# A change to a kernel

A Trainium2 kernel in raw Bass for eight cores. Each change is traced through the code before it is run; then its result is given, and at the end why.

## The inputs

From the reference program:

~~~python
D_MODEL = 2048
BATCH = 4
SEQ = 2048
DEPTH = 1
DEC_BATCH = 128
DEC_SEQ = 8
N_META = 16
SSD_HEADS = 32
SSD_HEAD_DIM = 64
SSD_D_INNER = SSD_HEADS * SSD_HEAD_DIM
SSD_GROUPS = 2
SSD_STATE = 128
SSD_CONV = 4
SSD_CONV_DIM = SSD_D_INNER + 2 * SSD_GROUPS * SSD_STATE
ML_HEADS = 8
ML_QK_DIM = 128
ML_V_DIM = 256
ML_D_INNER = ML_HEADS * ML_V_DIM
MIX_WIDTH = SSD_D_INNER + ML_D_INNER
D_FF = 5632
FFN_CONV = 3
CHUNK = 128
EPS = 1e-6
IN_SIZES = [SSD_D_INNER,
            SSD_CONV_DIM,
            SSD_HEADS,
            ML_HEADS * ML_QK_DIM,
            ML_HEADS * ML_QK_DIM,
            ML_D_INNER,
            ML_HEADS,
            ML_HEADS,
            ML_D_INNER]
IN_COLS = int(sum(IN_SIZES))
IN_SPLITS = [int(s) for s in np.cumsum(IN_SIZES)[:-1]]
def setup_inputs(seed: int = 0) -> dict:
    key = jax.random.key(seed)
    ks = jax.random.split(key, 32)
    f32 = jnp.float32
    nrm = lambda kk, shape, s: jax.random.normal(kk, shape, f32) * s
    dt0 = jnp.exp(jax.random.uniform(ks[16], (DEPTH, SSD_HEADS), f32, math.log(1e-3), math.log(1e-1)))
    return {
        "x_prompt": nrm(ks[0], (BATCH, SEQ, D_MODEL), 1.0),
        "x_sample": nrm(ks[1], (DEC_BATCH, DEC_SEQ, D_MODEL), 1.0),
        "state_ssd_conv": nrm(ks[2], (DEPTH, DEC_BATCH, SSD_CONV - 1, SSD_CONV_DIM), 1.0),
        "state_ssd": nrm(ks[3], (DEPTH, DEC_BATCH, SSD_HEADS, SSD_HEAD_DIM, SSD_STATE), 0.1),
        "state_mlstm_C": nrm(ks[4], (DEPTH, DEC_BATCH, ML_HEADS, ML_QK_DIM, ML_V_DIM), 0.1),
        "state_mlstm_n": jnp.abs(nrm(ks[5], (DEPTH, DEC_BATCH, ML_HEADS, ML_QK_DIM), 0.5)),
        "state_mlstm_m": nrm(ks[6], (DEPTH, DEC_BATCH, ML_HEADS), 0.5),
        "state_ffn_conv": nrm(ks[7], (DEPTH, DEC_BATCH, FFN_CONV - 1, 2 * D_FF), 1.0),
        "meta_tokens": nrm(ks[8], (N_META, D_MODEL), 1.0),
        "norm1_w": 1.0 + nrm(ks[9], (DEPTH, D_MODEL), 0.02),
        "w_in": nrm(ks[10], (DEPTH, D_MODEL, IN_COLS), D_MODEL ** -0.5),
        "ssd_conv_w": nrm(ks[11], (DEPTH, SSD_CONV, SSD_CONV_DIM), SSD_CONV ** -0.5),
        "ssd_conv_b": nrm(ks[12], (DEPTH, SSD_CONV_DIM), 0.02),
        "ssd_dt_bias": dt0 + jnp.log(-jnp.expm1(-dt0)),
        "ssd_A_log": jnp.log(jax.random.uniform(ks[13], (DEPTH, SSD_HEADS), f32, 1.0, 16.0)),
        "ssd_D": 1.0 + nrm(ks[14], (DEPTH, SSD_HEADS), 0.02),
        "ssd_norm_w": 1.0 + nrm(ks[15], (DEPTH, SSD_D_INNER), 0.02),
        "ml_i_bias": nrm(ks[17], (DEPTH, ML_HEADS), 0.1) - 1.0,
        "ml_f_bias": jax.random.uniform(ks[18], (DEPTH, ML_HEADS), f32, 3.0, 6.0),
        "ml_norm_w": 1.0 + nrm(ks[19], (DEPTH, ML_D_INNER), 0.02),
        "w_out": nrm(ks[20], (DEPTH, MIX_WIDTH, D_MODEL), MIX_WIDTH ** -0.5),
        "norm2_w": 1.0 + nrm(ks[21], (DEPTH, D_MODEL), 0.02),
        "w_up": nrm(ks[22], (DEPTH, D_MODEL, 2 * D_FF), D_MODEL ** -0.5),
        "ffn_conv_w": nrm(ks[23], (DEPTH, FFN_CONV, 2 * D_FF), FFN_CONV ** -0.5),
        "ffn_conv_b": nrm(ks[24], (DEPTH, 2 * D_FF), 0.02),
        "w_down": nrm(ks[25], (DEPTH, D_FF, D_MODEL), D_FF ** -0.5),
        "final_norm_w": 1.0 + nrm(ks[26], (D_MODEL,), 0.02),
    }
~~~

## The kernel

This version passes the check below. Parts that the changes do not touch are left out, as marked.

~~~python
import contextlib
import numpy as np
import concourse.bass as bass
import concourse.mybir as mybir
from concourse.bass_utils import run_bass_kernel_spmd
F32 = mybir.dt.float32
BF16 = mybir.dt.bfloat16
AF = mybir.ActivationFunctionType
ALU = mybir.AluOpType
AX = mybir.AxisListType
D = 2048
KC = 16
# ... lines 13 to 15 left out
EPS = 1e-6
# ... lines 17 to 19 left out
CF, LF = 9, 114
# ... lines 21 to 26 left out
LT = [LF] * 9 + [128]
# ... lines 28 to 64 left out
for n_, (name_, _) in enumerate(UNITS):
# ... lines 66 to 69 left out
    def __init__(self, at, by=1):
        self.at = at
# ... lines 72 to 103 left out
    st = []
# ... lines 105 to 119 left out
ORDER = [9] + list(range(9))
PREVC = {c: p for p, c in zip(ORDER, ORDER[1:])}
# ... lines 122 to 125 left out
QKV_STEPS = merge([("qk", n, h) for n in range(QK_SEGS) for h in range(2)] + halves("v", 40), QKV_SIDE)
O_STEPS = merge(halves("o", 40),
                [("ml", 9), ("cl", 0), ("cl", 1), ("kt", 9), ("kq", 9, 0), ("kq", 9, 1), ("sn0",), ("mp", 0, 0), ("mp", 0, 1)] +
# ... lines 129 to 138 stand in the diff
def build_nc(at):
    nc = bass.Bass("TRN2", target_bir_lowering=False)
    def din(name, shape, dt=F32):
# ... lines 142 to 161 left out
    with es:
        es.enter_context(nc.allow_non_contiguous_dma(reason="small strided state layouts"))
        def sb(name, shape, dt=F32):
            return es.enter_context(nc.sbuf_tensor(name, list(shape), dt))
        PS = es.enter_context(nc.psum_tensor("ps", [128, 4096], F32))
        def bank(i, n=1):
            return PS[:, i * 512:(i + n) * 512]
        def bankb(i):
            return PS[:, i * 512:(i + 1) * 512].bitcast(BF16)
# ... lines 171 to 177 stand in the diff
        rden = sb("rden", [128, 4, 8]); rsm = sb("rsm", [128, 2])
        AB = 197120
        arena = sb("arena", [128, AB // 2], BF16)
        def vb(off, n):
            assert off % 4 == 0 and off + 2 * n <= AB, (off, n)
            return arena[:, off // 2:off // 2 + n]
# ... lines 184 to 188 left out
        sel2, selT = cf[:, CF_SEL:CF_SEL + 16], cf[0:16, CF_SELT:CF_SELT + 128]
        identb, neg0, neg2 = cb[:, CB_ID:CB_ID + 128], cb[:, CB_N0:CB_N0 + 128], cb[:, CB_N2:CB_N2 + 128]
        onesb, sel2b, sel3 = cb[:, CB_ONE:CB_ONE + 1], cb[:, CB_SEL2:CB_SEL2 + 16], cb[:, CB_SEL3:CB_SEL3 + 32]
# ... lines 192 to 202 left out
        GT0 = R3 + 46160
# ... lines 204 to 208 left out
        sk = vf(GT0 + 7040, 80).rearrange("p (c h) -> p c h", c=10)
        thr = vf(GT0 + 7360, 80).rearrange("p (c h) -> p c h", c=10)
        decm = vf(GT0 + 7680, 72).rearrange("p (c h) -> p c h", c=9)
# ... lines 212 to 214 left out
        Sst, Sb, Cst = vf(SB0, 2048), vb(SB0 + 8192, 2048), vf(SB0 + 12288, 2048)
        WK = SB0 + 20480
# ... lines 217 to 249 left out
        o_ = [WK]
        def f4(n):
            v = vf(o_[0], n)
            o_[0] += 4 * n
            return v
        def f2(n):
            v = vb(o_[0], n)
            o_[0] += 2 * n
            return v
# ... lines 259 to 269 left out
        o_[0] = zst_base
# ... lines 271 to 274 left out
        etmp = [f4(512) for _ in range(2)]
        dtmp = vf(et_off, 1024)
        MT = [f2(512) for _ in range(2)]
        zs = f4(2048)
        snw = f4(2048)
        ybf = xtail
        assert o_[0] <= END, (o_[0], END)
# ... lines 282 to 293 stand in the diff
        CSb2 = vf(o_[0], 2048)
        v_c = [f2(2048), v_c1]
        yml = f2(2048)
        ml_base = o_[0]
        mnw = f4(2048)
        ob = [f4(512) for _ in range(5)]
        qm = [vb(R3 + 36928 + 4608 + 2048 * i, 1024).rearrange("p (h t) -> p h t", h=8) for i in range(2)]
        CSb = [f4(2048), f4(2048), CSb2]
        ks = [vb(SB0 + 4096, 1024), vb(SB0 + 10240, 1024)]
        assert o_[0] <= END, (o_[0], END)
# ... lines 304 to 310 stand in the diff
        hm = [vf(R3 + 36928 + 4616 * j, T) for j in range(16)]
        sq2, acc2 = vf(R3 + 36928 + 4616 * 16, T), vf(R3 + 36928 + 4616 * 17, T)
        xn2 = ygM
        gT = vb(R3, 44 * TY).rearrange("p (k t) -> p k t", k=44)
# ... lines 315 to 326 left out
        s_pe = sem("pe_done"); s_act = sem("act_done"); s_dve = sem("dve_done"); s_pool = sem("pool_done")
# ... lines 328 to 344 left out
        n_SSi, n_SSo, n_CSi, n_CSo = ([[Count(at, 16) for _ in range(2)] for _ in range(3)] for _ in range(4))
        n_zst, n_ob = ([Count(at, 16) for _ in range(n)] for n in (4, 5))
        n_qk, n_og = ([Count(at, 16) for _ in range(2)] for _ in range(2))
        n_hm, n_hmo, n_h2 = ([Count(at, 16) for _ in range(4)] for _ in range(3))
        def h64(ap):
            return ap.rearrange("p (h q) -> p h q", q=64)
        def chunk(c):
# ... lines 352 to 357 stand in the diff
            return LX[i - 9], xnT[:, :, OX[i - 9]:OX[i - 9] + LX[i - 9]]
        def xin_v(i):
            L = nm_src(i)[0]
# ... lines 361 to 365 left out
        def pe_prog(e):
# ... lines 367 to 582 left out
            for st in QKV_STEPS:
# ... lines 584 to 615 left out
                elif st[0] == "bt":
                    c = st[1]
                    L, off, _, _ = chunk(c)
                    if c != 9:
# ... lines 620 to 623 left out
                        e.wait_ge(s_act, at["exp", PREVC[c], 7])
# ... lines 625 to 627 left out
                elif st[0] == "yi":
                    c, hf = st[1:]
                    L, off, _, _ = chunk(c)
                    if hf == 0:
                        e.wait_ge(s_dve, at["yadd", PREVC[c], 1])
# ... lines 633 to 639 left out
                elif st[0] == "b":
                    c, hq = st[1:]
                    L, off, neg, _ = chunk(c)
# ... lines 643 to 696 left out
            def kq(c, hf, b):
                L, _, _, _ = chunk(c)
# ... lines 699 to 701 left out
                m.then_inc(s_pe, pe("kq", c, hf))
            def kt(c):
# ... lines 704 to 706 left out
                m.then_inc(s_pe, pe("kt", c))
            for st in O_STEPS:
# ... lines 709 to 716 left out
                elif st[0] == "kt":
                    e.wait_ge(s_qk[1], at["qk_in", 9])
                    kt(9)
                elif st[0] == "kq":
                    kq(9, st[2], 2 + st[2])
# ... lines 722 to 734 stand in the diff
                    if i == 0:
                        e.wait_ge(s_dve, at["qmks", q])
                    if i % 2 == 0:
                        e.wait_ge(s_act, at["Cscs", q, hf])
                        for h in range(4 * hf, 4 * hf + 4):
                            e.matmul(bank(2 + h // 2)[:, (h % 2) * 256:(h % 2) * 256 + 256], lhsT=qm[q % 2][:, h, :], rhs=Csc[hf][:, (h % 4) * 256:(h % 4) * 256 + 256],
                                     start=False, stop=q == 15 and h % 2 == 1)
                            m = e.matmul(bank(6)[:, h:h + 1], lhsT=qm[q % 2][:, h, :], rhs=nscs[:, q, h:h + 1], start=False, stop=q == 15 and h == 7)
                        m.then_inc(s_pe, pe("nums", q, hf))
# ... lines 744 to 753 left out
            for st in P1_STEPS:
# ... lines 755 to 767 left out
                        m.then_inc(s_pe, pe("p1", n))
                        if sg == 2:
                            at["w_used", ("p", j)] = pe.n
# ... lines 771 to 792 stand in the diff
                    L = LT[c]
                    e.wait_ge(s_dve, at["WT", c, hf])
                    e.wait_ge(s_act, at["Csc", c, hf])
# ... lines 796 to 813 stand in the diff
                    L = LT[c]
                    if i:
                        e.wait_ge(s_dve, at["C_add", c, i - 1])
                    elif c:
# ... lines 818 to 824 stand in the diff
            e.wait_ge(s_dve, at["C_add", 8, 3])
            e.wait_ge(s_dve, at["yml", 8, 1])
            for j in range(16):
                if j >= 2:
                    e.wait_ge(s_dve, at["hm", j - 2])
                chan_block("p", 16 + j, 0, ygM, SEG_T, 3 * (j % 2), ("p2", j))
# ... lines 831 to 836 left out
            for j in range(44):
                for gv in range(2):
                    b0 = 3 * ((gv + 1) % 2)
# ... lines 840 to 848 left out
            for j in range(16):
                b0 = 3 * (j % 2)
                if j >= 2:
                    e.wait_ge(s_dve, at["h2", j - 2])
                for kc in range(44):
# ... lines 854 to 859 left out
                    if i % 16 == 15:
                        m.then_inc(s_pe, pe("w_used", ("dn", i // 16)))
# ... lines 862 to 868 left out
        def act_prog(e):
            def own():
                e.wait_ge(s_act, act.n)
            def nm_sq(i):
# ... lines 873 to 878 left out
                e.activation(out=sq_v(i), in_=xin_v(i), func=AF.Square).then_inc(s_act, act("nm_sq", i))
            def nm_rt(i):
# ... lines 881 to 885 left out
                e.activation(out=rbt[i % 2][:, 0:L], in_=bank(b)[:, 0:L], func=AF.Sqrt, bias=EPS).then_inc(s_act, act("nm_rt", i))
            def soft(tag, g, L, n):
# ... lines 888 to 890 left out
                e.activation(out=g["T1"][0:L, 0:n], in_=g["T1"][0:L, 0:n], func=AF.Ln, bias=1.0).then_inc(s_act, act("l1", tag))
# ... lines 892 to 903 left out
            for blk in range(19):
                if blk < 18:
# ... lines 906 to 909 left out
                    e.activation(out=cbufP[i][:, 3:3 + PT], in_=bank(3 * i, 3)[:, 0:PT], func=AF.Copy).then_inc(s_act, act("pconv_in", blk))
                    own()
                    e.activation(out=caccP[i][:, 0:PT], in_=cbufP[i][:, 3:3 + PT], func=AF.Identity, bias=cbi[:, blk:blk + 1], scale=cw[:, blk, 3:4]).then_inc(s_act, act("ptap", blk))
# ... lines 913 to 916 left out
            for st in PK_STEPS:
                if st[0] == "pxt":
# ... lines 919 to 922 left out
                    e.activation(out=x_tokp[0:LP, hf * 1024:hf * 1024 + 1024], in_=bankb(6)[0:LP, :], func=AF.Copy).then_inc(s_act, act("px_tok", c, hf))
                elif st[0] == "pbt":
# ... lines 925 to 928 left out
                    e.activation(out=B_tokp[0:LP, :], in_=bankb(6)[0:LP, 0:256], func=AF.Copy).then_inc(s_act, act("pB_tok", c))
            e.wait_ge(s_pe, at["psu", 8])
            e.wait_ge(s_dve, at["kst", 17])
            e.activation(out=Sst, in_=bank(2, 4), func=AF.Copy).then_inc(s_act, act())
            own()
            e.activation(out=Sb, in_=Sst, func=AF.Copy).then_inc(s_act, act("S_pre"))
            at["Sb", 0, 0] = at["Sb", 0, 1] = act.n
            def C_pre(cbk):
                e.wait_ge(s_pe, at["pC", 9 * cbk + 8])
                e.activation(out=Cst[:, cbk * 512:cbk * 512 + 512], in_=bank(6 + cbk % 2), func=AF.Copy).then_inc(s_act, act("C_pre", cbk))
            for st in PV_STEPS:
# ... lines 940 to 943 left out
                else:
# ... lines 945 to 948 left out
                    e.activation(out=vst[n % 3][0:LP, :], in_=bank(n % 2)[0:LP, :], func=AF.Copy).then_inc(s_act, act("vst", n))
# ... lines 950 to 955 left out
            for tag, g, L, cs, NC in (("f", gF, LF, slice(0, 9), 9), ("s", gS, 128, slice(9, 10), 1)):
# ... lines 957 to 960 left out
                e.activation(out=ecum[0:L, cs, :], in_=Wv[0:L, :, 0:32], func=AF.Exp).then_inc(s_act, act())
# ... lines 962 to 977 left out
            for blk in range(21):
                if blk < 20:
# ... lines 980 to 990 left out
                    e.activation(out=cacc[i][:, 0:CW1 - 3], in_=cb_[:, 3:CW1], func=AF.Identity, bias=cbi[:, blk:blk + 1], scale=cw[:, blk, 3:4]).then_inc(s_act, act("tap", blk))
# ... lines 992 to 998 left out
            def x_tok_ev(c, hf, b):
                L = LT[c]
                e.wait_ge(s_pe, at["xt", c, hf])
                if c != 9 and hf == 0:
                    e.wait_ge(s_pe, at["py", PREVC[c], 7])
                    e.wait_ge(s_dve, at["dadd", PREVC[c]])
                    e.wait_ge(s_dve, at["xtail", PREVC[c]])
                e.activation(out=x_tok[0:L, hf * 1024:hf * 1024 + 1024], in_=bankb(b)[0:L, :], func=AF.Copy).then_inc(s_act, act("x_tok", c, hf))
            def B_tok_ev(c, b):
# ... lines 1008 to 1013 left out
                e.activation(out=B_tok[0:L, :], in_=bankb(b)[0:L, 0:256], func=AF.Copy).then_inc(s_act, act("B_tok", c))
            own()
            for st in Z_STEPS:
# ... lines 1017 to 1032 left out
                elif st[0] == "sp":
# ... lines 1034 to 1037 left out
                    e.activation(out=Sbs[hf], in_=SS[q % 3][:, hf * 1024:hf * 1024 + 1024], func=AF.Copy).then_inc(s_act, act("Sbs", q, hf))
# ... lines 1039 to 1043 left out
            for st in QKV_STEPS:
                if st[0] in ("qk", "v"):
# ... lines 1046 to 1052 left out
                    if st[0] == "qk":
                        w_ = QKSEG[n % 3][1]
                        e.activation(out=qst[m % 3][:, 0:w_], in_=bank(n % 3)[:, 0:w_], func=AF.Copy).then_inc(s_act, act("qk_ev", n))
                    else:
                        L = LT[n % 10]
                        e.activation(out=qst[m % 3][0:L, :], in_=bank(n % 3)[0:L, :], func=AF.Copy).then_inc(s_act, act("v_ev", n))
                elif st[0] == "xt":
                    x_tok_ev(st[1], st[2], 7)
                elif st[0] == "bt":
                    c = st[1]
                    L = LT[c]
                    if c != 9:
                        B_tok_ev(c, 7)
                        e.wait_ge(s_dve, at["mt", PREVC[c], 7])
                    e.wait_ge(s_pe, at["CB", c])
                    e.activation(out=CBs[0:L, :, 0:L], in_=bank(3)[0:L, 0:256].rearrange("p (g t) -> p g t", g=2)[:, :, 0:L], func=AF.Copy).then_inc(s_act, act("CB_sb", c))
# ... lines 1069 to 1077 left out
                elif st[0] == "su" and st[1] < 8:
# ... lines 1079 to 1081 left out
                    e.activation(out=Sb[:, hf * 1024:hf * 1024 + 1024], in_=Sst[:, hf * 1024:hf * 1024 + 1024], func=AF.Copy).then_inc(s_act, act("Sb", c + 1, hf))
                elif st[0] == "g":
# ... lines 1084 to 1087 left out
                    e.activation(out=zs[0:L, :], in_=y[0:L, :], func=AF.Square, accum_out=ssqS[0:L, c:c + 1]).then_inc(s_act, act())
                    own()
                    if c != 9:
                        e.wait_ge(s_dve, at["ybf", PREVC[c]])
                    e.activation(out=rsm[0:L, 0:1], in_=ssqS[0:L, c:c + 1], func=AF.Sqrt, bias=EPS, scale=1.0 / D).then_inc(s_act, act("ssqS", c))
                elif st[0] == "yt":
# ... lines 1094 to 1096 left out
                    e.activation(out=ygS[:, hf * 8:hf * 8 + 8, off:off + L], in_=bankb(7).rearrange("p (j t) -> p j t", j=8)[:, :, 0:L], func=AF.Copy).then_inc(s_act, act("ygT", c, hf))
# ... lines 1098 to 1102 left out
            for st in O_STEPS:
                if st[0] == "o":
# ... lines 1105 to 1111 left out
                    e.activation(out=ob[n % 5][0:L, :], in_=bank(n % 2)[0:L, :], func=AF.Tanh, scale=0.5).then_inc(s_act, act("o_ev", n))
                    if n >= 2:
                        og_store(n - 2)
                elif st[0] == "mp":
                    q, hf = st[1:]
                    e.wait_ge(s_CSi[q % 3][hf], at["CS_in", q, hf])
                    if q:
                        e.wait_ge(s_pe, at["nums", q - 1, hf])
                    else:
                        e.wait_ge(s_dve, at["nnew"])
                    for j in range(4):
                        h = 4 * hf + j
                        m = e.activation(out=Csc[hf][:, j * 256:j * 256 + 256], in_=CSb[q % 3][:, h * 256:h * 256 + 256], func=AF.Copy, scale=decms[:, h, q:q + 1])
                    m.then_inc(s_act, act("Cscs", q, hf))
            og_store(38)
# ... lines 1127 to 1140 stand in the diff
                for hf in range(2):
                    e.wait_ge(s_CSo[i][hf], at["CS_out", (15, 13, 14)[i], hf])
            for st in P1_STEPS:
                if st[0] == "sfin":
                    e.wait_ge(s_pe, at["nums", 15, 1])
# ... lines 1146 to 1157 stand in the diff
                    sq_heads(c, hf, 4)
                    rt_heads(c, hf)
                elif st[0] in ("yn", "sy"):
                    c, hf = (9, st[1]) if st[0] == "sy" else st[1:]
                    L, off = LT[c], OT[c]
                    e.wait_ge(s_pe, at["yn", c, hf])
                    e.activation(out=ygM[:, hf * 8:hf * 8 + 8, off:off + L], in_=bankb(7).rearrange("p (j t) -> p j t", j=8)[:, :, 0:L], func=AF.Copy).then_inc(s_act, act("ygM", c, hf))
            for j in range(16):
# ... lines 1166 to 1168 left out
                e.activation(out=sq2, in_=hm[j], func=AF.Square).then_inc(s_act, act("sq2", j))
            e.wait_ge(s_pe, at["n2"])
            e.activation(out=acc2, in_=bank(0, 3)[:, 0:T], func=AF.Sqrt, bias=EPS).then_inc(s_act, act("r2"))
# ... lines 1172 to 1174 left out
            for j in range(44):
                for gv in range(2):
# ... lines 1177 to 1184 left out
                    e.activation(out=cb_[:, 0:FT], in_=ps[:, 0:FT], func=AF.Copy).then_inc(s_act, act())
                    e.activation(out=cbs[:, :, 2:10], in_=pss, func=AF.Copy).then_inc(s_act, act())
                    e.wait_ge(s_fh[(j // 4) % 3], at["fh_in", j // 4])
                    e.activation(out=cbs[:, :, 0:2], in_=fhv, func=AF.Copy).then_inc(s_act, act())
                    e.activation(out=pff[:, jj, :], in_=ps[:, FT - 2:FT], func=AF.Copy).then_inc(s_act, act())
                    own()
                    e.activation(out=fhv, in_=pss[:, :, 6:8], func=AF.Copy).then_inc(s_act, act("up_in", j, gv))
                    e.activation(out=ac[:, 0:CW2 - 2], in_=cb_[:, 2:CW2], func=AF.Identity, bias=fbi[:, jj:jj + 1], scale=fw[:, jj, 2:3]).then_inc(s_act, act("ftap", j, gv))
                e.wait_ge(s_dve, at["fconv", j, 0])
                e.activation(out=caf[0][:, 0:CW2 - 2], in_=caf[0][:, 0:CW2 - 2], func=AF.Silu).then_inc(s_act, act("g_silu", j))
            for j in range(16):
                for si, (o, n) in enumerate(SEG_Y):
# ... lines 1197 to 1199 left out
                    e.activation(out=sqf, in_=h2[j][:, o:o + n], func=AF.Square).then_inc(s_act, act("sqf", j, si))
            for si, (o, n) in enumerate(SEG_Y):
                e.wait_ge(s_pe, at["nf", si])
                e.activation(out=accf[:, o:o + n], in_=bank(si)[:, 0:n], func=AF.Sqrt, bias=EPS).then_inc(s_act, act("rf", si))
        def dve_prog(e):
            def own():
                e.wait_ge(s_dve, dve.n)
            def tt(out, a, b, op, *ev):
                return e.tensor_tensor(out=out, in0=a, in1=b, op=op).then_inc(s_dve, dve(*ev))
            def stt(out, a, s, b, op0, op1, *ev):
                return e.scalar_tensor_tensor(out=out, in0=a, scalar=s, in1=b, op0=op0, op1=op1).then_inc(s_dve, dve(*ev))
            def copy(out, a, *ev):
                return e.tensor_copy(out=out, in_=a).then_inc(s_dve, dve(*ev))
            def recip(out, a, *ev):
                return e.reciprocal(out=out, in_=a).then_inc(s_dve, dve(*ev))
            def nm(i):
# ... lines 1216 to 1218 left out
                if i >= 9:
                    if i >= 11:
                        e.wait_ge(s_pe, at["nm_ps", i - 2])
                    e.tensor_reduce(out=sst[i % 2][:, 0:L], in_=sq_v(i).rearrange("p k t -> p t k"), axis=AX.X, op=ALU.add).then_inc(s_dve, dve("nm_red", i))
# ... lines 1223 to 1284 left out
            e.tensor_scalar(out=gP["SK"][0:LP, :], in0=gP["SK"][0:LP, :], scalar1=QKS, scalar2=None, op0=ALU.mult).then_inc(s_dve, dve("sk", "p"))
# ... lines 1286 to 1327 left out
            for tag, g, L, NC in (("f", gF, LF, 9), ("s", gS, 128, 1)):
                def v3(ap, w, L=L, NC=NC):
                    return ap[0:L, 0:w * NC].rearrange("p (c h) -> p c h", c=NC)
                cs = slice(0, 9) if tag == "f" else slice(9, 10)
# ... lines 1332 to 1394 left out
            for tag, g, L, cs, NC in (("f", gF, LF, slice(0, 9), 9), ("s", gS, 128, slice(9, 10), 1)):
# ... lines 1396 to 1399 left out
                e.wait_ge(s_act, at["sk", tag])
                e.tensor_scalar(out=sk[0:L, cs, :], in0=sk[0:L, cs, :], scalar1=QKS, scalar2=None, op0=ALU.mult).then_inc(s_dve, dve("gates_done"))
# ... lines 1402 to 1411 left out
            for st in Z_STEPS:
# ... lines 1413 to 1418 left out
                elif st[0] == "sp":
                    q, hf = st[1:]
                    r = q % 2
                    if hf == 0:
# ... lines 1423 to 1428 left out
                        e.tensor_scalar(out=Bm[r], in0=B_tok[:, :], scalar1=sel2[:, q:q + 1], scalar2=None, op0=ALU.mult).then_inc(s_dve, dve("CmBm", q))
# ... lines 1430 to 1456 left out
            for st in QKV_STEPS:
# ... lines 1458 to 1470 left out
                elif st[0] == "b":
                    c, hq = st[1:]
                    L = LT[c]
                    if hq == 1 and c != 9:
                        e.wait_ge(s_pe, at["yt", PREVC[c], 1])
# ... lines 1476 to 1497 left out
                elif st[0] == "g":
# ... lines 1499 to 1504 left out
                    recip(rsm[0:L, 1:2], rsm[0:L, 0:1])
# ... lines 1506 to 1508 left out
                    else:
                        e.wait_ge(s_pe, at["su", c, 1])
                    stt(ybf[0:L, :], y[0:L, :], rsm[0:L, 1:2], snw[0:L, :], ALU.mult, ALU.mult, "ybf", c)
# ... lines 1512 to 1525 stand in the diff
                    if hf == 0:
                        continue
                    cbk, c = n // 10, n % 10
                    L = LT[c]
# ... lines 1530 to 1539 left out
                elif st[0] == "sn0":
# ... lines 1541 to 1546 left out
                    copy(nscs[:, :, :], nnew[:, :, :])
                    own()
                    tt(nnew[:, :, :], nnew[:, :, :], nupd[:, :].rearrange("p (h s) -> p s h", h=8), ALU.add, "nnew")
                elif st[0] == "mp" and st[2] == 0:
                    q, r = st[1], st[1] % 2
                    if q >= 2:
# ... lines 1553 to 1559 stand in the diff
                        e.wait_ge(s_CSi[q % 3][i // 2], at["CS_in", q, i // 2])
                    e.wait_ge(s_act, at["Cscs", q, i // 2])
                    e.wait_ge(s_pe, at["cus", q, i])
                    for j in range(2):
# ... lines 1564 to 1584 stand in the diff
                    if c != 9:
                        e.wait_ge(s_pe, at["yn", PREVC[c], 1])
                for j in range(4):
                    h = 4 * hf + j
                    stt(yml[0:L, h * 256:(h + 1) * 256], bank(b0 + j // 2)[0:L, (j % 2) * 256:(j % 2) * 256 + 256], f_[:, j:j + 1], og[c % 2][0:L, h * 256:(h + 1) * 256],
                        ALU.mult, ALU.mult, "yml", c, hf)
            for st in P1_STEPS:
                if st[0] == "p1":
# ... lines 1593 to 1596 left out
                    o, w_ = QKSEG[sg]
                    e.wait_ge(s_pe, at["p1", n])
                    e.wait_ge(s_xr[j % 3], at["xr_in", j])
# ... lines 1600 to 1640 stand in the diff
                tt(hm[j], hm[j], bank(3 * (j % 2), 3)[:, 0:T], ALU.add, "hm", j)
                e.wait_ge(s_act, at["sq2", j])
                own()
                if j == 0:
                    copy(acc2, sq2, "acc2", j)
                else:
                    tt(acc2, acc2, sq2, ALU.add, "acc2", j)
# ... lines 1648 to 1668 left out
            for j in range(16):
                e.wait_ge(s_pe, at["dn", j])
# ... lines 1671 to 1687 left out
        def pool_prog(e):
# ... lines 1689 to 1691 left out
            e.memset(ssqM[:], 0.0).then_inc(s_pool, pool("zeroed"))
# ... lines 1693 to 1697 left out
        def sp_prog(e):
# ... lines 1699 to 1748 left out
            for st in QKV_STEPS:
# ... lines 1750 to 1762 left out
                elif st[0] == "b" and st[2] == 0 and st[1] != 9:
                    e.wait_ge(s_act, at["ssqS", PREVC[st[1]]])
# ... lines 1765 to 1774 left out
            def ml_load(c):
                r = c % 2
                L, o = LT[c], OT[c]
                e.dma_start(out=qc[r][:, :, 0:L], in_=qks[0, :, :, o:o + L]).then_inc(s_qk[r], n_qk[r]())
                e.dma_start(out=kc_[r][:, :, 0:L], in_=qks[1, :, :, o:o + L]).then_inc(s_qk[r], n_qk[r]())
                for r0, r1 in cut(L):
                    e.dma_start(out=v_c[r][r0:r1, :], in_=vsp[c, r0:r1, :]).then_inc(s_qk[r], n_qk[r]("qk_in", c))
# ... lines 1782 to 1809 left out
            def xr_load(j):
                if j >= 3:
                    e.wait_ge(s_h1[j % 3], at["h1_out", j - 3])
                e.dma_start(out=h1b[j % 3], in_=xres[j]).then_inc(s_xr[j % 3], n_xr[j % 3]("xr_in", j))
            for st in P1_STEPS:
# ... lines 1815 to 1818 left out
                elif st[0] == "ml":
                    c = st[1]
                    if c == 1:
                        e.wait_ge(s_dve, at["yml", 9, 1])
                        e.wait_ge(s_pe, at["cus", 15, 3])
                    elif c:
                        e.wait_ge(s_dve, at["yml", c - 2, 1])
                        e.wait_ge(s_pe, at["cu", c - 2, 3])
                    ml_load(c)
                    og_load(c)
                elif st[0] == "p1" and st[2] and st[1] % 3 == 2:
# ... lines 1830 to 1837 stand in the diff
            e.wait_ge(s_pe, at["yn", 8, 1])
            e.wait_ge(s_pst, at["p_C"])
            for i in range(3):
                e.wait_ge(s_h1[i], at["h1_out", 15 - (15 - i) % 3])
# ... lines 1842 to 1887 left out
        for _ in range(3):
# ... lines 1889 to 1903 left out
def weight_map(w):
# ... lines 1905 to 1920 left out
    dn = chan_units(w_dn)
# ... lines 1922 to 1959 left out
    for L in lens:
# ... lines 1961 to 1994 left out
        st = {k: w[k][0, sl] for k in ("state_ssd_conv", "state_ssd", "state_mlstm_C", "state_mlstm_n", "state_mlstm_m", "state_ffn_conv")}
# ... lines 1996 to 2020 left out
~~~

## The check

Each version is built for the chip and then run in the instruction-level simulator with its race detector on. The run must end, and the outputs must be finite and agree with the reference within bounds. A version can fail by a data race, a semaphore race, a deadlock, NaN or inf, wrong values, a read of memory that it has not written, or a refusal by the build. The simulator fills memory that was never written with NaN and refuses most reads of bytes that still belong to an earlier tile.

## Change 1, to the kernel above

~~~diff
--- before.py
+++ after.py
@@ -129,10 +129,12 @@
                 [s for q in range(16) for s in ([("ms", q, 0), ("ms", q, 1)] + ([("mp", q + 1, 0)] if q < 15 else []) + [("ms", q, 2), ("ms", q, 3)] +
                                                 ([("mp", q + 1, 1)] if q < 15 else []))])
 def ml_steps(c):
-    st = [("ml", c + 1)] if c < 8 else []
-    st += [("kt", c), ("kq", c, 0), ("cd", c), ("kq", c, 1), ("nu", c, 0), ("cu", c, 0), ("cu", c, 1), ("nu", c, 1), ("cu", c, 2), ("cu", c, 3)]
+    def nxt(*st):
+        return [st] if c < 8 else []
+    st = nxt("ml", c + 1) + [("nu", c, 0), ("cu", c, 0), ("cu", c, 1)] + nxt("kt", c + 1) + [("ho", c, 0)] + nxt("cs", c + 1, 0)
+    st += [("nu", c, 1)] + nxt("kq", c + 1, 0) + [("cu", c, 2), ("cu", c, 3)] + nxt("kq", c + 1, 1) + [("ho", c, 1)] + nxt("cs", c + 1, 1)
     return st + [("yn", c, 0), ("yn", c, 1)]
-P1_SIDE = [("sfin",), ("sy", 0), ("sy", 1)]
+P1_SIDE = [("sfin",), ("cs", 0, 0), ("cs", 0, 1), ("sy", 0), ("sy", 1), ("kt", 0), ("kq", 0, 0), ("kq", 0, 1)]
 for c_ in range(9):
     P1_SIDE += ml_steps(c_)
 P1_STEPS = [("og", 9), ("ml", 0)] + merge([("p1", n, h) for n in range(48) for h in range(2)], P1_SIDE)
@@ -171,7 +173,7 @@
         cf = sb("cfs", [128, CF_N]); cb = sb("cbs", [128, CB_N], BF16); pp = sb("pps", [128, PP_N])
         gw = sb("gw", [128, KC, 48], BF16)
         halo_s = sb("halo_s", [128, 20, 16, 3]); pcv = sb("pcv", [128, 20, 3]); pff = sb("pff", [128, 88, 2])
-        nst = sb("nst", [128, 8]); nsf = sb("nsf", [128, 8]); nsc = sb("nsc", [128, 8], BF16)
+        nst = sb("nst", [128, 8]); nsf = sb("nsf", [128, 8]); nsc = sb("nsc", [128, 2, 8], BF16)
         nall = sb("nall", [128, 16, 8]); nnew = sb("nnew", [128, 16, 8]); nscs = sb("nscs", [128, 16, 8], BF16)
         mall = sb("mall", [8, 16]); mnew = sb("mnew", [8, 16])
         mrow = sb("mrow", [128, 8])[:, :]; ssqS = sb("ssqS", [128, 16]); ssqM = sb("ssqM", [128, 10, 8])
@@ -282,12 +284,12 @@
         o_[0] = R3 + 36928
         Csc = [f2(1024) for _ in range(2)]
         nupd = f4(128)
-        assert o_[0] <= GT0
+        ksal1, WT1 = vb(o_[0], 1024), vb(o_[0] + 2048, 1024)
+        assert o_[0] + 4096 <= GT0
         o_[0] = SB0
         qc = [f2(1024).rearrange("p (h t) -> p h t", h=8) for _ in range(2)]
         kc_ = [f2(1024).rearrange("p (h t) -> p h t", h=8) for _ in range(2)]
-        ksal = f2(1024)
-        WT = f2(1024)
+        ksal, WT = ([f2(1024), v] for v in (ksal1, WT1))
         assert o_[0] <= SB0 + 12288
         o_[0] = WK
         v_c1 = f2(2048)
@@ -304,7 +306,7 @@
         o_[0] = ml_base
         og = [f4(2048) for _ in range(2)]
         h1b = [f4(1154) for _ in range(3)]
-        jk = f4(256)
+        jk = [f4(256) for _ in range(4)]
         assert o_[0] <= END, (o_[0], END)
         ygS = XT
         ygM = vb(0, 16 * T).rearrange("p (b t) -> p b t", b=16)
@@ -352,6 +354,8 @@
             return LT[c], OT[c], (neg2 if c == 9 else neg0), (U2 if c == 9 else U0)
         def cut(L):
             return [(0, 112), (112, L)] if L == LF else [(0, L)]
+        def par(c):
+            return 0 if c == 9 else c % 2
         def nm_src(i):
             if i < 9:
                 return LP, xnP[:, :, LP * i:LP * i + LP]
@@ -722,13 +726,13 @@
                 elif st[0] == "sn0":
                     e.wait_ge(s_dve, at["ksal", 9])
                     for h in range(8):
-                        m = e.matmul(bank(7)[:, h * 16:h * 16 + 16], lhsT=ksal[:, h * 128:(h + 1) * 128], rhs=sel2b, start=True, stop=True)
+                        m = e.matmul(bank(7)[:, h * 16:h * 16 + 16], lhsT=ksal[0][:, h * 128:(h + 1) * 128], rhs=sel2b, start=True, stop=True)
                     m.then_inc(s_pe, pe("nups"))
                     e.wait_ge(s_dve, at["WT", 9, 1])
                     for h in range(8):
-                        e.matmul(bank(2 + h // 2)[:, (h % 2) * 256:(h % 2) * 256 + 256], lhsT=WT[:, h * 128:(h + 1) * 128], rhs=v_c[1][:, h * 256:(h + 1) * 256],
+                        e.matmul(bank(2 + h // 2)[:, (h % 2) * 256:(h % 2) * 256 + 256], lhsT=WT[0][:, h * 128:(h + 1) * 128], rhs=v_c[1][:, h * 256:(h + 1) * 256],
                                  start=h % 2 == 0, stop=False)
-                        e.matmul(bank(6)[:, h:h + 1], lhsT=WT[:, h * 128:(h + 1) * 128], rhs=onesb, start=h == 0, stop=False)
+                        e.matmul(bank(6)[:, h:h + 1], lhsT=WT[0][:, h * 128:(h + 1) * 128], rhs=onesb, start=h == 0, stop=False)
                 elif st[0] == "ms":
                     q, i = st[1:]
                     hf = i // 2
@@ -771,22 +775,27 @@
                 elif st[0] in ("sy", "yn"):
                     c, hf = (9, st[1]) if st[0] == "sy" else st[1:]
                     L = LT[c]
-                    e.wait_ge(s_dve, at["yml", c, 1])
+                    e.wait_ge(s_dve, at["yml", c, hf])
                     if hf:
                         e.wait_ge(s_act, at["ygM", c, 0])
+                    elif c == 8:
+                        e.wait_ge(s_act, at["ygM", 7, 1])
                     elif c != 9:
-                        e.wait_ge(s_dve, at["ksal", c])
+                        e.wait_ge(s_dve, at["ksal", c + 1])
                     for j in range(8):
                         m = e.transpose(bankb(7)[:, j * 128:j * 128 + L], yml[0:L, (hf * 8 + j) * 128:(hf * 8 + j) * 128 + 128], identb[0:L, 0:L])
                     m.then_inc(s_pe, pe("yn", c, hf))
                 elif st[0] == "kt":
                     c = st[1]
                     e.wait_ge(s_qk[c % 2], at["qk_in", c])
-                    e.wait_ge(s_act, at["ygM", PREVC[c], 1])
+                    if c == 1:
+                        e.wait_ge(s_dve, at["ksal", 0])
+                    else:
+                        e.wait_ge(s_act, at["ygM", c - 2 if c else 9, 1])
                     kt(c)
                 elif st[0] == "kq":
                     c, hf = st[1:]
-                    e.wait_ge(s_dve, at["WT", c, 0] if hf else at["yml", PREVC[c], 1])
+                    e.wait_ge(s_dve, at["WT", c, 0] if hf else at["WT", c - 1, 1] if c else at["yml", 9, 1])
                     kq(c, hf, 3)
                 elif st[0] == "nu":
                     c, hf = st[1:]
@@ -796,18 +805,18 @@
                     e.wait_ge(s_dve, at["nsc", c])
                     if hf:
                         e.wait_ge(s_dve, at["yml", c, 0])
-                        e.wait_ge(s_act, at["ssqM", c, 0])
                     else:
+                        e.wait_ge(s_dve, at["yml", PREVC[c], 1])
                         e.wait_ge(s_dve, at["ksal", c])
                         for h in range(8):
-                            e.matmul(bank(6)[:, 8 + h:9 + h], lhsT=ksal[0:L, h * 128:(h + 1) * 128], rhs=onesb[0:L, :], start=True, stop=True)
+                            e.matmul(bank(6)[:, 8 + h:9 + h], lhsT=ksal[par(c)][0:L, h * 128:(h + 1) * 128], rhs=onesb[0:L, :], start=True, stop=True)
                     for j in range(4):
                         h = 4 * hf + j
                         np_ = bank(4 + j // 2)[0:L, (j % 2) * 256:(j % 2) * 256 + 256]
-                        e.matmul(np_, lhsT=WT[0:L, h * L:h * L + L], rhs=v_c[c % 2][0:L, h * 256:(h + 1) * 256], start=j % 2 == 0, stop=False)
+                        e.matmul(np_, lhsT=WT[par(c)][0:L, h * L:h * L + L], rhs=v_c[c % 2][0:L, h * 256:(h + 1) * 256], start=j % 2 == 0, stop=False)
                         e.matmul(np_, lhsT=qc[c % 2][:, h, 0:L], rhs=Csc[hf][:, j * 256:j * 256 + 256], start=False, stop=j % 2 == 1)
-                        e.matmul(bank(6)[0:L, h:h + 1], lhsT=WT[0:L, h * L:h * L + L], rhs=onesb[0:L, :], start=True, stop=False)
-                        m = e.matmul(bank(6)[0:L, h:h + 1], lhsT=qc[c % 2][:, h, 0:L], rhs=nsc[:, h:h + 1], start=False, stop=True)
+                        e.matmul(bank(6)[0:L, h:h + 1], lhsT=WT[par(c)][0:L, h * L:h * L + L], rhs=onesb[0:L, :], start=True, stop=False)
+                        m = e.matmul(bank(6)[0:L, h:h + 1], lhsT=qc[c % 2][:, h, 0:L], rhs=nsc[:, c % 2, h:h + 1], start=False, stop=True)
                     m.then_inc(s_pe, pe("nu", c, hf))
                 elif st[0] == "cu":
                     c, i = st[1:]
@@ -818,7 +827,7 @@
                         e.wait_ge(s_dve, at["C_add", c - 1, 3])
                     for j in range(2):
                         h = 2 * i + j
-                        m = e.matmul(bank(2)[:, j * 256:j * 256 + 256], lhsT=ksal[0:L, h * 128:(h + 1) * 128], rhs=v_c[c % 2][0:L, h * 256:(h + 1) * 256], start=True, stop=True)
+                        m = e.matmul(bank(2)[:, j * 256:j * 256 + 256], lhsT=ksal[par(c)][0:L, h * 128:(h + 1) * 128], rhs=v_c[c % 2][0:L, h * 256:(h + 1) * 256], start=True, stop=True)
                     m.then_inc(s_pe, pe("cu", c, i))
             e.wait_ge(s_dve, at["h1", 47])
             e.wait_ge(s_act, at["ygM", 8, 1])
@@ -1127,14 +1136,17 @@
             og_store(39)
             def sq_heads(c, hf, b0):
                 L = LT[c]
+                own()
                 for j in range(4):
-                    own()
-                    m = e.activation(out=jk[0:L, :], in_=bank(b0 + j // 2)[0:L, (j % 2) * 256:(j % 2) * 256 + 256], func=AF.Square, accum_out=ssqM[0:L, c, 4 * hf + j:4 * hf + j + 1])
-                    m.then_inc(s_act, act("ssqM", c, hf))
+                    m = e.activation(out=jk[j][0:L, :], in_=bank(b0 + j // 2)[0:L, (j % 2) * 256:(j % 2) * 256 + 256], func=AF.Square, accum_out=ssqM[0:L, c, 4 * hf + j:4 * hf + j + 1])
+                m.then_inc(s_act, act("ssqM", c, hf))
             def rt_heads(c, hf):
                 L = LT[c]
                 e.wait_ge(s_dve, at["rin", c, hf])
-                e.activation(out=rden[0:L, 2, 4 * hf:4 * hf + 4], in_=rden[0:L, 2, 4 * hf:4 * hf + 4], func=AF.Sqrt, scale=1.0 / 256).then_inc(s_act, act("rt", c, hf))
+                own()
+                for j in range(4 * hf, 4 * hf + 4):
+                    m = e.activation(out=rden[0:L, 0, j:j + 1], in_=ssqM[0:L, c, j:j + 1], func=AF.Sqrt, scale=1.0 / 256, bias=rden[0:L, 2, j:j + 1])
+                m.then_inc(s_act, act("rt", c, hf))
             for i in range(5):
                 e.wait_ge(s_ob[i], at["og_st", 35 + i])
             for i in range(3):
@@ -1146,12 +1158,15 @@
                     for hf in range(2):
                         sq_heads(9, hf, 2 + 2 * hf)
                         rt_heads(9, hf)
-                elif st[0] == "cd":
-                    c = st[1]
-                    for hf in range(2):
-                        e.wait_ge(s_dve, at["cdec", c])
-                        e.wait_ge(s_pe, at["nu", c - 1, hf] if c else at["nums", 15, hf])
-                        e.activation(out=Csc[hf], in_=Cst[:, hf * 1024:hf * 1024 + 1024], func=AF.Copy).then_inc(s_act, act("Csc", c, hf))
+                elif st[0] == "cs":
+                    c, hf = st[1:]
+                    e.wait_ge(s_pe, at["nu", c - 1, hf] if c else at["nums", 15, hf])
+                    if c:
+                        e.wait_ge(s_dve, at["C_add", c - 1, 2 * hf + 1])
+                    for j in range(4):
+                        h = 4 * hf + j
+                        m = e.activation(out=Csc[hf][:, j * 256:j * 256 + 256], in_=Cst[:, h * 256:h * 256 + 256], func=AF.Copy, scale=decm[:, c, h:h + 1])
+                    m.then_inc(s_act, act("Csc", c, hf))
                 elif st[0] == "nu":
                     c, hf = st[1:]
                     e.wait_ge(s_pe, at["nu", c, hf])
@@ -1512,14 +1527,14 @@
             def ksal_of(c):
                 L = LT[c]
                 e.wait_ge(s_pe, at["kt", c])
-                tt(ksal[0:L, :].rearrange("p (h d) -> p h d", h=8), bankb(7)[0:L, :].rearrange("p (h d) -> p h d", h=8), sk[0:L, c, :].unsqueeze(2).to_broadcast([L, 8, 128]),
+                tt(ksal[par(c)][0:L, :].rearrange("p (h d) -> p h d", h=8), bankb(7)[0:L, :].rearrange("p (h d) -> p h d", h=8), sk[0:L, c, :].unsqueeze(2).to_broadcast([L, 8, 128]),
                    ALU.mult, "ksal", c)
             def WT_of(c, hf, b):
                 L, _, _, U = chunk(c)
                 e.wait_ge(s_pe, at["kq", c, hf])
                 for j in range(4):
                     h = 4 * hf + j
-                    stt(WT[0:L, h * L:h * L + L], bank(b)[0:L, j * L:j * L + L], sk[0:L, c, h:h + 1], U[0:L, 0:L], ALU.mult, ALU.mult, "WT", c, hf)
+                    stt(WT[par(c)][0:L, h * L:h * L + L], bank(b)[0:L, j * L:j * L + L], sk[0:L, c, h:h + 1], U[0:L, 0:L], ALU.mult, ALU.mult, "WT", c, hf)
             for st in O_STEPS:
                 if st[0] == "o":
                     n, hf = st[1:]
@@ -1553,7 +1568,7 @@
                         e.wait_ge(s_pe, at["cus", q - 2, 3])
                         e.memset(qm[r][:, :, 8 * (q - 2):8 * (q - 2) + 8], 0.0).then_inc(s_dve, dve())
                     copy(qm[r][:, :, 8 * q:8 * q + 8], qc[1][:, :, 8 * q:8 * q + 8])
-                    e.tensor_scalar(out=ks[r], in0=ksal[:, :], scalar1=sel2[:, q:q + 1], scalar2=None, op0=ALU.mult).then_inc(s_dve, dve("qmks", q))
+                    e.tensor_scalar(out=ks[r], in0=ksal[0][:, :], scalar1=sel2[:, q:q + 1], scalar2=None, op0=ALU.mult).then_inc(s_dve, dve("qmks", q))
                 elif st[0] == "ms":
                     q, i = st[1:]
                     if i % 2 == 0:
@@ -1564,21 +1579,19 @@
                         h = 2 * i + j
                         v = CSb[q % 3][:, h * 256:h * 256 + 256]
                         stt(v, v, decms[:, h, q:q + 1], bank(7)[:, j * 256:j * 256 + 256], ALU.mult, ALU.add, "cadd", q, i)
+            def head_den(c, hf):
+                L = LT[c]
+                dn, ad, t_ = bank(6)[0:L, 4 * hf:4 * hf + 4], rden[0:L, 1, 4 * hf:4 * hf + 4], rden[0:L, 2, 4 * hf:4 * hf + 4]
+                stt(ad, dn, -1.0, thr[0:L, c, 4 * hf:4 * hf + 4], ALU.mult, ALU.max)
+                own()
+                tt(ad, ad, dn, ALU.max)
+                own()
+                stt(t_, ad, EPS, ad, ALU.mult, ALU.mult, "rin", c, hf)
             def head_out(c, hf, b0):
                 L = LT[c]
-                dn, ad, t_, f_ = (rden[0:L, i, 4 * hf:4 * hf + 4] for i in range(4))
-                copy(dn, bank(6)[0:L, 4 * hf:4 * hf + 4])
-                own()
-                stt(ad, dn, -1.0, dn, ALU.mult, ALU.max)
-                own()
-                tt(ad, ad, thr[0:L, c, 4 * hf:4 * hf + 4], ALU.max)
-                own()
-                stt(t_, ad, 256.0 * EPS, ad, ALU.mult, ALU.mult)
-                own()
-                e.wait_ge(s_act, at["ssqM", c, hf])
-                tt(t_, t_, ssqM[0:L, c, 4 * hf:4 * hf + 4], ALU.add, "rin", c, hf)
+                f_ = rden[0:L, 3, 4 * hf:4 * hf + 4]
                 e.wait_ge(s_act, at["rt", c, hf])
-                recip(f_, t_)
+                recip(f_, rden[0:L, 0, 4 * hf:4 * hf + 4])
                 own()
                 if hf == 0:
                     e.wait_ge(s_og[c % 2], at["og_in", c])
@@ -1600,41 +1613,46 @@
                     v = h1b[j % 3][:, o:o + w_]
                     tt(v, v, bank(n % 2)[:, 0:w_], ALU.add, "h1", n)
                 elif st[0] == "sfin":
+                    for hf in range(2):
+                        e.wait_ge(s_pe, at["nums", 15, hf])
+                        head_den(9, hf)
                     head_out(9, 0, 2)
                     head_out(9, 1, 4)
                 elif st[0] == "kt":
                     c = st[1]
-                    if c:
-                        e.wait_ge(s_pe, at["cu", c - 1, 3])
+                    if c >= 2:
+                        e.wait_ge(s_pe, at["cu", c - 2, 3])
+                    elif c == 1:
+                        e.wait_ge(s_pe, at["nums", 15, 1])
                     ksal_of(c)
                 elif st[0] == "kq":
                     c, hf = st[1:]
-                    if hf == 0 and c:
-                        e.wait_ge(s_pe, at["nu", c - 1, 1])
+                    if hf == 0 and c >= 2:
+                        e.wait_ge(s_pe, at["nu", c - 2, 1])
                     WT_of(c, hf, 3)
-                elif st[0] == "cd":
+                elif st[0] == "cs" and st[2] == 0:
                     c = st[1]
                     own()
-                    v = Cst[:, :].rearrange("p (h v) -> p h v", h=8)
-                    tt(v, v, decm[:, c, :].unsqueeze(2).to_broadcast([128, 8, 256]), ALU.mult, "cdec", c)
+                    if c >= 2:
+                        e.wait_ge(s_pe, at["nu", c - 2, 1])
                     tt(nsf[:], nst[:], decm[:, c, :], ALU.mult)
-                    own()
-                    if c:
-                        e.wait_ge(s_pe, at["nu", c - 1, 1])
-                    copy(nsc[:], nsf[:], "nsc", c)
+                    tt(nsc[:, c % 2, :], nst[:], decm[:, c, :], ALU.mult, "nsc", c)
                 elif st[0] == "nu":
                     c, hf = st[1:]
                     e.wait_ge(s_pe, at["nu", c, hf])
                     if hf == 0:
                         tt(nst[:], nsf[:], bank(6)[:, 8:16], ALU.add, "n_new", c)
-                    head_out(c, hf, 4)
+                    head_den(c, hf)
+                elif st[0] == "ho":
+                    head_out(st[1], st[2], 4)
                 elif st[0] == "cu":
                     c, i = st[1:]
-                    v = Cst[:, i * 512:i * 512 + 512]
                     e.wait_ge(s_pe, at["cu", c, i])
                     e.wait_ge(s_act, at["Csc", c, i // 2])
-                    own()
-                    tt(v, v, bank(2), ALU.add, "C_add", c, i)
+                    for j in range(2):
+                        h = 2 * i + j
+                        v = Cst[:, h * 256:h * 256 + 256]
+                        stt(v, v, decm[:, c, h:h + 1], bank(2)[:, j * 256:j * 256 + 256], ALU.mult, ALU.add, "C_add", c, i)
             for j in range(16):
                 e.wait_ge(s_pe, at["p2", j])
                 e.wait_ge(s_hm[j % 4], at["hm_in", j])
@@ -1830,8 +1848,8 @@
                     j = st[1] // 3
                     e.wait_ge(s_dve, at["h1", 3 * j + 2])
                     e.dma_start(out=h1s[j], in_=h1b[j % 3]).then_inc(s_h1[j % 3], n_h1[j % 3]("h1_out", j))
-                    if j + 3 < 16:
-                        xr_load(j + 3)
+                    if 1 <= j < 14:
+                        xr_load(j + 2)
             e.wait_ge(s_dve, at["C_add", 8, 3])
             e.dma_start(out=p_C, in_=Cst).then_inc(s_pst, n_pst("p_C"))
             e.dma_start(out=p_n, in_=nst[:]).then_inc(s_out, n_out())
~~~

### Trace

1. The hunks, in order.
   - `ml_steps`/`P1_SIDE`: software-pipelined order; step "cd" becomes "cs" and a new step "ho" appears.
   - `nsc` becomes [128, 2, 8] bf16.
   - `ksal` and `WT` gain second buffers `ksal1`, `WT1` after `nupd`.
   - `jk` becomes four f32 tiles of 256.
   - `par(c)` is added.
   - PE: indexed `ksal`/`WT`; new waits for "yn", "kt", "kq", "nu" (banks 2 to 7).
   - ACT: `sq_heads`, `rt_heads` and "cs" are rewritten.
   - DVE: `head_den` is split from `head_out`; `C_add` fuses the decay; "cs" handles nsf/nsc; waits change.
   - SP: `xr_load(j + 2)` for 1 <= j < 14.

2. Order of side steps. Prologue: sfin, cs 0 0, cs 0 1, sy 0, sy 1, kt 0, kq 0 0, kq 0 1. Then for c: ml c+1, nu c 0, cu c 0, cu c 1, kt c+1, ho c 0, cs c+1 0, nu c 1, kq c+1 0, cu c 2, cu c 3, kq c+1 1, ho c 1, cs c+1 1, yn c 0, yn c 1. For c = 8 the c+1 steps vanish, so `decm[:, c, h:h + 1]` stays at c <= 8 of its 9 rows.

3. Space. From ml_base: og 16384 + h1b 3·4616 = 13848 + jk 4096 = 34328. The same base holds mnw 8192 + ob 10240 + CSb 16384 = 34816, already under its own `assert`. The new end is lower. ksal1/WT1: R3+36928 + 4096 + 512 = R3+41536, ending at R3+45632 < GT0 = R3+46160. `nsc` grows by 16 bytes; that total cannot be formed.

4. Do the new regions alias live data? `qm` sits at R3+36928+4608 = R3+41536 and R3+43584, so ksal1 is qm[0] and WT1 is qm[1]. The first ksal1 write is c = 1: `elif c == 1: e.wait_ge(s_pe, at["nums", 15, 1])`, the last reader of qm. WT1 is written later on DVE (kq 1 0 follows kt 1), behind the same wait. Later `hm` loads cover the region; SP waits `at["yn", 8, 1]`, after every PE read. jk lies inside CSb[1]; ACT waits all CS_out for 15, 13, 14 before P1. Closed.

5. Old buffers. ks[1] = SB0+10240 is WT[0]. The first chunk-0 WT write waits `at["kq", 0, 0]` from PE, issued after cus 15; the Trainium skill says matmuls complete in program order. ksal[0] for c = 0 follows kt 0 likewise. For c >= 2 the ksal write waits cu c-2 3 and WT waits nu c-2 1, which are the last readers of each parity (par(9) = 0 agrees with sn0's `ksal[0]`, `WT[0]`).

6. Bank 7. Users in PE order: cus, sy 0, sy 1, kt 0, kt 1, yn 0 0, yn 0 1, kt 2, and so on.
   - sy 0 waits yml 9,0, which DVE reaches past cadd 15 3 and several `own()`s.
   - kt 0 waits ygM 9,1; kt 1 waits ksal 0; kt c waits ygM c-2,1.
   - yn c 0 waits ksal c+1; yn 8 0 waits ygM 7,1; yn c 1 waits ygM c,0.
   Each names, or for sy 0 comes after, the reader of the previous contents.

7. Banks 3 and 2. kq 0 0 waits yml 9,1 (bank 3 held the sample numerators, and ACT's squares precede it through rt). kq c 0 waits WT c-1,1; kq c 1 waits WT c,0. cu 0 0 carries no wait of its own, but PE already waited yml 9,1. cu c 0 waits C_add c-1,3. Since `C_add` now has two increments per i, does the event name the last? `dve(*ev)` records at each call, so the second overwrites, as with the four WT increments. Closed.

8. Banks 4 to 6. nu c 0 waits yml PREVC,1; nu c 1 waits yml c,0. The removed wait on ssqM c,0 is implied: yml follows `at["rt", c, hf]`, and ACT's rt follows its own squares. Bank 6 is read by `head_den` before that yml on DVE, so PE never writes it during a read. In sfin, `e.wait_ge(s_pe, at["nums", 15, hf])` at hf = 0 would admit a bank-6 read while nums 15 1 runs; however, DVE has already passed ms 15 3, which waited cus 15,3, later on PE than nums 15 1. No collision.

9. Arithmetic. head_den: ad = max(-dn, thr), then max(ad, dn) = max(|dn|, thr); t = EPS·ad². ACT: sqrt(ssq/256 + t). Formerly sqrt((256·EPS·ad² + ssq)/256). Equal. Every DVE op there has at most one PSUM tensor; the Trainium skill's vector-input limit for PSUM is kept. The ACT bias is a [L, 1] fp32 pointer, which the ScalarE page allows.

10. rden hazards. Slot 2 is rewritten at nu c+1 hf, after ho c hf waited rt c,hf. Slot 0 is rewritten by ACT after rin c+1,hf, and `own()` inside head_den puts the old recip behind that. ACT's ssqM read has `own()`. jk tiles and accumulator columns are distinct within a call, and `own()` opens the next call.

11. Cst. Chunk c: ACT reads heads of hf after C_add c-1, 2hf+1; DVE writes after `at["Csc", c, i // 2]`. DVE's `own()` is gone; is the read-after-write on Cst still ordered? ACT's Csc c waited C_add c-1 for the same heads, and DVE waits Csc c, so the chain reaches back through ACT. For c = 0 Cst comes from ACT's C_pre, with `own()` in sfin before the read. Value: Cst·decm + update, while Csc = Cst·decm, as before. decm was written well before qmks 15, which PE nums 15 waited for and ACT waits on.

12. nst/nsf/nsc. cs c 0 does `own()`, so n_new c-1 is visible; nsc[c%2] is guarded by nu c-2 1. n_new c reads nsf after nu c,0, which waited nsc c, a later count than nsf. nu c 1 still reads nsc[c%2] while cs c+1 fills the other half. Closed.

13. Cycles? DVE ho c 0 needs ACT rt c 0, which needs rin from nu c 0; PE nu c 1 needs yml c,0; ACT cs c+1 0 needs C_add c 1. DVE yml c,0 waits yn c-1,1, from the previous block. cs c+1 1 waits C_add c 3, whose Csc c,1 came a block earlier. Apart from sfin, where ACT's rt waits for DVE's `head_den` and DVE's later `head_out` waits for rt, each wait points to an earlier step or an earlier engine in the same step. SP ml c+1 waits yml c-1,1 and cu c-1,3, both earlier; readers of qc, kc_ and v_c of that parity precede.

14. SP prefetch. j = 1 loads 3 (after h1_out 0), j = 2 loads 4, j = 13 loads 15. The earlier code began at 3 too, so 0 to 2 come from left-out lines. Load j+2 is issued at step 3j+2, before DVE needs it at 3j+6. No gap or duplicate.

15. Forecast. The riskiest access is ksal1/WT1 over qm, closed by the c == 1 wait on nums 15,1; next is Cst without `own()`, closed through Csc. Remaining doubt lies in left-out lines and the 16-byte growth. The change should pass.

Verdict before the run: it passes the check (chance of passing: 88 in 100).

### Result

The version passed the check.

## Why change 1 passed

A near version deadlocked:

~~~text
DeadlockException: Deadlock detected!
simulate(): machine quiescent with 5 timeline(s) still parked — deadlock:
  Core 0: PE waits for ACT, ACT waits for PE.
  Core 0: PE is stuck at I-9421 (EventSemaphore, just before kernel.py:710): act_done (Sem101) is 763 and must be >= 768. ACT I-20926 (Activation, kernel.py:1138) would add 1, but comes 5 instructions after I-20921, where ACT is stuck; 706 more instructions would add to it.
[cut]
~~~

From that version to this one:

~~~diff
--- before.py
+++ after.py
@@ -789,5 +789,8 @@
                     c = st[1]
                     e.wait_ge(s_qk[c % 2], at["qk_in", c])
-                    e.wait_ge(s_act, at["ygM", c - 1 if c else 9, 1] if c < 2 else at["ygM", c - 2, 1])
+                    if c == 1:
+                        e.wait_ge(s_dve, at["ksal", 0])
+                    else:
+                        e.wait_ge(s_act, at["ygM", c - 2 if c else 9, 1])
                     kt(c)
                 elif st[0] == "kq":
~~~

The fragile place is the wait before `kt(1)`. `ml_steps` now puts `nxt("kt", c + 1)` in block c, so PE issues kt 1 before nu 0 1, yn 0 0 and yn 0 1. The last user of bank 7 before kt 1 is kt 0, and its reader is DVE's `ksal_of(0)`. `e.wait_ge(s_dve, at["ksal", 0])` names exactly that reader, and it depends only on earlier work.

The near version waited for `at["ygM", c - 1 if c else 9, 1]`, which for c = 1 is ygM 0,1. ACT produces that only after PE's yn 0 1, which stands behind kt 1 on the same queue.

The message fits. ACT, after Csc 1,0, needs nu 0 1. Still missing before ygM 0,1 are ssqM 0,1, rt 0,1, Csc 1,1, ygM 0,0 and ygM 0,1: five increments, and 763 + 5 = 768. I-20926 as the fourth square of `sq_heads` is likely: the nu wait, the `own()` wait and four activations run from I-20921 to I-20926.

The rule comes from the code: a queue cannot wait for a count whose producer needs a later instruction of that queue.

The trace in hindsight. The forecast was right. Step 6 decided it: it names "kt 1 waits ksal 0" and gives bank 7's order as sy 1, kt 0, kt 1, yn 0 0. Step 13 adds the search for cycles, but speaks of waits in general and does not test kt 1 against yn 0 1, the pair that deadlocked in the near version. The numbers recount: 34328 against 34816, and R3+45632 below R3+46160. Step 14 relied on left-out lines for loads 0 to 2, and step 3 left the total with the 16-byte `nsc` growth open; the build and the run settle both for the checker. Timing and order on a chip: not run.

To carry over. When a software-pipelined step moves ahead of another on one engine's queue, check for its first trips that each wait names a reader already reachable, not a result of an instruction now behind it on that queue.
